# A change to a kernel

A Trainium2 kernel in Tile. Each change is traced through the code before it is run; then its result is given, and at the end why.

## The inputs

From the reference program:

~~~python
D_MODEL = 2048
BATCH = 1
SEQ = 256
DEPTH = 1
LRU_WIDTH = D_MODEL
LRU_HEADS = 16
LRU_HEAD_DIM = LRU_WIDTH // LRU_HEADS
CONV_W = 4
LRU_C = 8.0
HEAD_DIM = 128
N_Q_HEADS = 16
N_KV_HEADS = 4
GQA_GROUP = N_Q_HEADS // N_KV_HEADS
WINDOW = 128
ATTN_WIDTH = N_Q_HEADS * HEAD_DIM
KV_WIDTH = N_KV_HEADS * HEAD_DIM
N_BRANCHES = 2
C_IN = 2 * LRU_WIDTH + ATTN_WIDTH + 2 * KV_WIDTH + N_BRANCHES * D_MODEL
SPLITS = tuple(np.cumsum([LRU_WIDTH, LRU_WIDTH, ATTN_WIDTH, KV_WIDTH, KV_WIDTH]).tolist())
FFN_HIDDEN = int(math.ceil(8 * D_MODEL / 3 / 256) * 256)
N_MOD = 6
EPS = 1e-6
kernel_name = "hybrid_rglru_swa_sink_adaln_block"
_drawn_inputs = setup_inputs
def setup_inputs(seed: int = 0) -> dict:
    key = jax.random.key(seed)
    ks = jax.random.split(key, 24)
    f32 = jnp.float32
    def nrm(k, shape, scale):
        return jax.random.normal(k, shape, f32) * scale
    a0 = jax.random.uniform(ks[11], (DEPTH, LRU_WIDTH), f32, 0.9, 0.999)
    p0 = a0 ** (1.0 / LRU_C)
    lru_lambda = jnp.log(p0) - jnp.log1p(-p0)
    return {
        "x": nrm(ks[0], (BATCH, SEQ, D_MODEL), 1.0),
        "c": nrm(ks[1], (BATCH, D_MODEL), 1.0),
        "ada_w": nrm(ks[2], (DEPTH, D_MODEL, N_MOD * D_MODEL), D_MODEL ** -0.5),
        "ada_b": nrm(ks[3], (DEPTH, N_MOD * D_MODEL), 0.01),
        "norm1_g": 1.0 + nrm(ks[4], (DEPTH, D_MODEL), 0.02),
        "w_in": nrm(ks[5], (DEPTH, D_MODEL, C_IN), D_MODEL ** -0.5),
        "b_in": nrm(ks[6], (DEPTH, C_IN), 0.01),
        "conv_w": nrm(ks[7], (DEPTH, CONV_W, LRU_WIDTH), CONV_W ** -0.5),
        "conv_b": nrm(ks[8], (DEPTH, LRU_WIDTH), 0.01),
        "lru_wa": nrm(ks[9], (DEPTH, LRU_HEADS, LRU_HEAD_DIM, LRU_HEAD_DIM), LRU_HEAD_DIM ** -0.5),
        "lru_ba": nrm(ks[10], (DEPTH, LRU_WIDTH), 0.01),
        "lru_wx": nrm(ks[12], (DEPTH, LRU_HEADS, LRU_HEAD_DIM, LRU_HEAD_DIM), LRU_HEAD_DIM ** -0.5),
        "lru_bx": nrm(ks[13], (DEPTH, LRU_WIDTH), 0.01),
        "lru_lambda": lru_lambda,
        "sinks": nrm(ks[14], (DEPTH, N_Q_HEADS), 0.5),
        "w_lru_out": nrm(ks[15], (DEPTH, LRU_WIDTH, D_MODEL), LRU_WIDTH ** -0.5),
        "w_attn_out": nrm(ks[16], (DEPTH, ATTN_WIDTH, D_MODEL), ATTN_WIDTH ** -0.5),
        "w_o": nrm(ks[17], (DEPTH, D_MODEL, D_MODEL), D_MODEL ** -0.5),
        "norm2_g": 1.0 + nrm(ks[18], (DEPTH, D_MODEL), 0.02),
        "w_ffn_in": nrm(ks[19], (DEPTH, D_MODEL, 2 * FFN_HIDDEN), D_MODEL ** -0.5),
        "w_ffn_out": nrm(ks[20], (DEPTH, FFN_HIDDEN, D_MODEL), FFN_HIDDEN ** -0.5),
        "final_g": 1.0 + nrm(ks[21], (D_MODEL,), 0.02),
    }
def setup_inputs(seed=0):
    import zlib
    import numpy as np
    out = dict(_drawn_inputs(seed))
    spreads = {}
    factors = {'ada_b': 2.782,
     'norm1_g': 4.259,
     'b_in': 4.816,
     'conv_b': 5.821,
     'lru_ba': 40.35,
     'lru_bx': 27.97,
     'sinks': 7.97,
     'norm2_g': 4.583,
     'final_g': 7.701}
    for name, (base, spread) in spreads.items():
        noise = np.random.default_rng([zlib.crc32(name.encode()), seed]).standard_normal(out[name].shape)
        drawn = base * np.exp(spread * noise) if base else spread * noise
        out[name] = __import__('jax').numpy.asarray(drawn.astype(out[name].dtype))
    for name, factor in factors.items():
        out[name] = (out[name] * factor).astype(out[name].dtype)
    return out
~~~

## The kernel

This version passes the check below. Parts that the changes do not touch are left out, as marked.

~~~python
import math
from contextlib import ExitStack
import concourse.bass as bass
import concourse.tile as tile
from concourse import mybir
from concourse.masks import make_identity
from concourse._compat import with_exitstack
F32 = mybir.dt.float32
F32R = mybir.dt.float32r
AF = mybir.ActivationFunctionType
ALU = mybir.AluOpType
AX = mybir.AxisListType
PSUM = bass.MemoryType.PSUM
P = 128
D = 2048
S = 256
NK = D // P
HID = 5632
NH = HID // P
EPS = 1e-6
NEG = -1.0e30
QK = 128 ** -0.5
CH = 1024
V_C, V_N1, V_N2 = 0, 16, 32
V_BIN = 48
V_CW = V_BIN + 88
V_CB = V_CW + 64
V_BA, V_BX, V_LAM = V_CB + 16, V_CB + 32, V_CB + 48
V_ADA = V_CB + 64
V_SINK = V_ADA + 96
NV = V_SINK + 16
SL_U, SL_LG, SL_Q, SL_K, SL_V, SL_GL, SL_GA = 0, 4, 8, 12, 13, 14, 18
ADA_T = (0, 1, 2, 3, 4)
PIECES = ((0, 3), (3, 7), (7, 11), (11, 16))
AHEAD, N_HI, N_LO, N_ADA, N_B4 = 6, 4, 3, 2, 23
SLACK = 1.5
T_PE, T_DVE, T_ACT, T_DMA = 2.62 / 1024, 1.13 / 1024, 0.95 / 1024, 1.46 / 1024
@with_exitstack
def hybrid_layer(
    ctx: ExitStack, tc, vecs, x_t, c_row, ada_t, ada_g, w_in, bv_row, lru_w, w_lru, w_att, w_o,
    w_f1, w_f2a, w_f2b, w_f2c, fg_row, out,
):
    nc = tc.nc
    ctx.enter_context(tc.manual_schedule())
    const = ctx.enter_context(tc.tile_pool(name="const", bufs=1))
    wp = ctx.enter_context(tc.tile_pool(name="wp", bufs=1))
    hp = ctx.enter_context(tc.tile_pool(name="hp", bufs=2))
    bp = ctx.enter_context(tc.tile_pool(name="bp", bufs=N_B4))
    ap_ = ctx.enter_context(tc.tile_pool(name="ap", bufs=1))
    sp = ctx.enter_context(tc.tile_pool(name="sp", bufs=2))
    ps_w = ctx.enter_context(tc.tile_pool(name="ps_w", bufs=4, space=PSUM))
    ps_m = ctx.enter_context(tc.tile_pool(name="ps_m", bufs=4, space=PSUM))
    dp = ctx.enter_context(tc.tile_pool(name="dp", bufs=1, space=bass.MemoryType.DRAM))
    used = {"b4": 0, "m": 0}
    room = {"b4": N_B4 - 1, "m": 4}
    def free(b4=0, m=0):
        used["b4"] -= b4
        used["m"] -= m
    def b4(name, dt=F32, shape=(4, S)):
        used["b4"] += 1
        return bp.tile([P, *shape], dt, tag="b4", name=name)
    def wtile(name):
        return ps_w.tile([P, 2, S], F32, tag="w", name=name)
    def mtile(name):
        used["m"] += 1
        return ps_m.tile([P, 512], F32, tag="m", name=name)
    def f32(ap):
        return ap.bitcast(F32)
    def rows(t):
        return slice(t * P, (t + 1) * P)
    c_ = [b4(f"c{i}", F32, (CH,)) for i in range(2)]
    for i in range(2):
        nc.sync.dma_start(c_[i][0:1, :], c_row[:, i * CH:(i + 1) * CH])
    vec = const.tile([P, NV], F32, name="vec")
    nc.sync.dma_start(vec, vecs)
    def load_x(name):
        ts = []
        for q in range(4):
            t = b4(f"{name}{q}")
            nc.sync.dma_start(t, x_t[:, 4 * q:4 * q + 4, :])
            ts.append(t)
        return ts
    xT = load_x("xT")
    ones = const.tile([P, P], F32, name="ones")
    nc.vector.memset(ones, 1.0)
    cact = const.tile([P, NK], F32, name="cact")
    nc.scalar.activation(cact, vec[:, V_C:V_C + NK], AF.Silu)
    crow = ap_.tile([P, D], F32, tag="pal", name="crow")
    for i in range(4):
        ps = mtile(f"c_ps{i}")
        nc.tensor.matmul(
            ps, lhsT=ones[0:1, :], rhs=c_[i // 2][0:1, (i % 2) * 512:(i % 2 + 1) * 512], start=True, stop=True
        )
        nc.scalar.activation(crow[:, i * 512:(i + 1) * 512], ps, AF.Silu)
    free(b4=2, m=4)
    ident = const.tile([P, P], F32, name="ident")
    make_identity(nc, ident)
    mask = const.tile([P, 256], F32, name="mask")
    nc.vector.memset(mask, 0.0)
    nc.gpsimd.affine_select(
        out=mask[:, 0:P], in_=mask[:, 0:P], compare_op=ALU.is_gt, fill=NEG, base=0,
        pattern=[[1, P]], channel_multiplier=-1,
    )
    nc.gpsimd.affine_select(
# ... lines 105 to 107 left out
    eps_t = const.tile([P, 1], F32, name="eps_t")
    nc.vector.memset(eps_t, EPS)
    clock = {"pe": 0.0, "dve": 0.0, "act": 0.0, "dma": 0.0}
    def charge(dve=0.0, act=0.0):
        clock["dve"] = max(clock["dve"], clock["pe"]) + dve
        clock["act"] = max(clock["act"], clock["pe"]) + act
    def load_time(cols):
        clock["dma"] = max(clock["dma"], clock["pe"]) + cols * T_DMA
        return clock["dma"] + 2
    posts = []
    sides = []
    def run_posts():
        for g in list(posts):
            try:
                charge(*next(g))
            except StopIteration:
                posts.remove(g)
    class Side:
        def __init__(self, gen, most=1):
            self.gen, self.most = gen, most
            self.cost = next(gen)
        def fits(self):
            c = self.cost
            return all(n == 0 or used[k] + n <= room[k] for k, n in zip(("b4", "m"), c[2:4])) and (len(c) < 5 or c[4]())
        def advance(self, force=False):
            if self.cost is None or not (force or self.fits()):
                return False
            charge(*self.cost[:2])
            self.cost = next(self.gen, None)
            return True
        def finish(self):
            while self.cost is not None:
                if not self.advance():
                    clock["pe"] += 1
    def run_sides(end):
        for s in sides:
            for _ in range(s.most):
                if s.cost is None:
                    break
                if max(clock["dve"], clock["pe"]) + s.cost[0] > end + SLACK:
                    if s.fits():
                        return
                    break
                if max(clock["act"], clock["pe"]) + s.cost[1] > end + SLACK or not s.advance():
                    break
    items = []
    live = {}
    at = {"load": 0, "hi": 0, "lo": 0}
    def do_load(i):
        src, cols = items[i][0], items[i][1]
        raw = wp.tile([P, CH], F32, tag="raw", name=f"raw{i}", bufs=AHEAD - 1)
        nc.sync.dma_start(raw[:, :cols], src)
        live[i] = [raw, None, None, load_time(cols)]
    def do_hi(i):
        cols, keep = items[i][1], items[i][4]
        if keep:
            hi = b4(f"hi{i}", F32R, (CH,))
        else:
            hi = wp.tile([P, CH], F32R, tag="hi", name=f"hi{i}", bufs=N_HI)
        nc.scalar.copy(hi[:, :cols], live[i][0][:, :cols])
        clock["act"] = max(clock["act"], live[i][3])
        charge(0, cols * T_ACT)
        live[i][1], live[i][3] = hi, clock["act"]
    def do_lo(i):
        cols, keep = items[i][1], items[i][4]
        if keep:
            lo = b4(f"lo{i}", F32R, (CH,))
        else:
            lo = wp.tile([P, CH], F32R, tag="lo", name=f"lo{i}", bufs=N_LO)
        raw, hi = live[i][0], live[i][1]
        nc.vector.tensor_tensor(lo[:, :cols], raw[:, :cols], f32(hi[:, :cols]), op=ALU.subtract)
        clock["dve"] = max(clock["dve"], live[i][3])
        charge(cols * T_DVE, 0)
        live[i][2], live[i][3] = lo, clock["dve"]
        live[i][0] = None
    def upto(what, fn, n):
        while at[what] < min(n, len(items)):
            fn(at[what])
            at[what] += 1
    def step(i):
        _, cols, mm, post, _, weight = items[i]
        run_posts()
        upto("load", do_load, i + AHEAD)
        upto("hi", do_hi, i + N_HI)
        upto("lo", do_lo, i + N_LO)
        _, hi, lo, t = live.pop(i)
        clock["pe"] = max(clock["pe"], t)
        end = clock["pe"] + cols * T_PE * weight
        mm(hi, lo)
        run_sides(end)
        clock["pe"] = end
        if post is not None:
            posts.append(post())
    def mm3(ps, l, r, start, stop):
        (lh, ll), (rh, rl) = l, r
        nc.tensor.matmul(ps, lhsT=lh, rhs=rh, start=start, stop=False, skip_group_check=True)
        nc.tensor.matmul(ps, lhsT=lh, rhs=rl, start=False, stop=False, skip_group_check=True)
        nc.tensor.matmul(ps, lhsT=ll, rhs=rh, start=False, stop=stop, skip_group_check=True)
    def add_slab(slab, name, act, k0, k1, post, in_rows=False, before=None):
        banks = []
        def products(a, b):
            def go(hi, lo):
                if a == k0:
                    if before is not None:
                        before()
                    banks.extend(wtile(f"{name}_{k0}_{i}") for i in range(2))
                for kt in range(a, b):
                    first, last = kt == k0, kt == k1 - 1
                    ah, al = act(kt)
                    c0 = (kt - a) * 512
                    if in_rows:
                        w = (hi[:, c0:c0 + 512], lo[:, c0:c0 + 512])
                        for t in range(2):
                            mm3(
                                banks[t].rearrange("p j n -> p (j n)"), (ah[:, rows(t)], al[:, rows(t)]), w, first, last
                            )
                    else:
                        for f in range(4):
                            cs = slice(c0 + f * P, c0 + (f + 1) * P)
                            mm3(
                                banks[f // 2][:, f % 2, :], (hi[:, cs], lo[:, cs]), (ah, al), first and f % 2 == 0, last
                            )
            return go
        for a in range(k0, k1, 2):
            b = min(a + 2, k1)
            items.append((
                slab[:, a * 512:b * 512], (b - a) * 512, products(a, b), (lambda: post(banks)) if b == k1 else None,
                False, 1,
            ))
    modc = const.tile([P, 6, NK], F32, name="modc")
    def ada_cols(todo, first=()):
        got = {}
        def fetch(i):
            if i < len(first):
                raws = first[i]
            elif i < len(todo):
                raw = wp.tile([P, D], F32, tag="araw", name=f"aw{todo[i][0]}_{todo[i][1]}", bufs=N_ADA)
                nc.sync.dma_start(raw, ada_t[ADA_T.index(todo[i][0]), todo[i][1]])
                raws = [raw]
            else:
                return
            got[i] = raws, load_time(D)
        yield 0, 0
        for i in range(N_ADA - 1):
            fetch(i)
        for i, (m, kt) in enumerate(todo):
            yield D * T_DVE + 0.1, 0, 0, 0, lambda: got[i][1] < clock["pe"] + 1.5
            fetch(i + N_ADA - 1)
            raws = got.pop(i)[0]
            v = V_ADA + m * NK + kt
            start, dst = vec[:, v:v + 1], modc[:, m, kt:kt + 1]
            n = D // len(raws)
            for j, r in enumerate(raws):
                nc.vector.tensor_tensor_reduce(
                    out=r, in0=r, in1=crow[:, j * n:(j + 1) * n], op0=ALU.mult, op1=ALU.add, scale=1.0,
                    scalar=start, accum_out=dst,
                )
                start = dst
            if m in (1, 4):
                g = (V_N1 if m == 1 else V_N2) + kt
                nc.vector.scalar_tensor_tensor(dst, dst, 1.0, vec[:, g:g + 1], op0=ALU.add, op1=ALU.mult)
            if m == 0:
                yield from modulated(kt)
    h_hi = hp.tile([P, NK, S], F32R, tag="h", name="h_hi")
    h_lo = hp.tile([P, NK, S], F32R, tag="h", name="h_lo")
    def hact(kt):
        while kt not in h_done:
            if not ada.advance():
                clock["pe"] += 1
        return h_hi[:, kt, :], h_lo[:, kt, :]
    normed = {}
    def x_norm(q, rx):
        nc.vector.tensor_tensor(xT[q], xT[q], rx.unsqueeze(1).broadcast_to([P, 4, S]), op=ALU.mult)
        normed[q] = True
    h_done = set()
    def modulated(kt):
        q = kt // 4
        if q not in normed:
            yield 1.13, 0
            x_norm(q, rx)
        yield 0, 0.9
        tj = sp.tile([P, S], F32, tag="t2", name=f"hx{kt}")
        nc.scalar.activation(
            tj, xT[q][:, kt % 4, :], AF.Identity, bias=modc[:, 0, kt:kt + 1], scale=modc[:, 1, kt:kt + 1],
        )
        nc.scalar.copy(h_hi[:, kt, :], tj)
        yield 0.33, 0
        nc.vector.tensor_tensor(h_lo[:, kt, :], tj, f32(h_hi[:, kt, :]), op=ALU.subtract)
        h_done.add(kt)
        if len(h_done) == NK:
            free(b4=4)
    START = [s + g for g in range(4) for s in (SL_U, SL_LG)] + [SL_K, SL_V] + list(range(SL_Q, SL_Q + 4))
    ready = set()
    acc = {}
    def start_post(i, s):
        def post(banks):
            if i == 0:
                acc[s] = b4(f"acc{s}")
            a = acc[s]
            if i > 0:
                for b in range(2):
                    a2 = a[:, 2 * b:2 * b + 2, :]
                    nc.vector.tensor_tensor(a2, banks[b], a2, op=ALU.add)
                yield 1.2, 0
            elif s == SL_V:
                for b in range(2):
                    nc.vector.tensor_tensor(
                        a[:, 2 * b:2 * b + 2, :], banks[b], bvb.rearrange("p (j n) -> p j n", n=S), op=ALU.add
                    )
                yield 1.2, 0
            else:
                for f in range(4):
                    v = V_BIN + 4 * s + f
                    nc.scalar.activation(a[:, f, :], banks[f // 2][:, f % 2, :], AF.Identity, bias=vec[:, v:v + 1])
                yield 0, 1.6
            if i == 0 and s == SL_V:
                free(b4=1)
            if i == len(PIECES) - 1:
                ready.add(s)
        return post
    def piece_ready(i):
        k0, k1 = PIECES[i]
        def before():
            if i == len(PIECES) - 1:
                sides[:0] = mix
        return before
    for i, (k0, k1) in enumerate(PIECES):
        for s in START:
            add_slab(
                w_in[s], f"wi{s}", hact, k0, k1, start_post(i, s), s == SL_V,
                piece_ready(i) if s == START[0] else None,
            )
    items[1], items[2] = items[2], items[1]
    bcs = {}
    def ada_rows():
        got = []
        def fetch(c):
            if c < NK:
                raw = wp.tile([P, D], F32, tag="araw", name=f"ag{c}", bufs=N_ADA)
                nc.sync.dma_start(raw, ada_g[c])
                got.append((raw, load_time(D)))
        yield 0, 0
        fetch(0)
        pa = ap_.tile([P, D], F32, tag="pal", name="pa")
        for kt in range(NK):
            yield D * T_DVE, 0, 0, 0, lambda: got[kt][1] < clock["pe"] + 1.5
            fetch(kt + 1)
            raw = got[kt][0]
            if kt == 0:
                nc.vector.tensor_scalar(pa, raw, cact[:, 0:1], None, op0=ALU.mult)
            else:
                nc.vector.scalar_tensor_tensor(pa, raw, cact[:, kt:kt + 1], pa, op0=ALU.mult, op1=ALU.add)
        for c in range(4):
            yield 0.6, 0
            b = V_ADA + 5 * NK + 4 * c
            dg = sp.tile([P, 4, P], F32, tag="t2", name=f"dg{c}")
            nc.vector.tensor_tensor(
                dg, ident.unsqueeze(1).broadcast_to([P, 4, P]), vec[:, b:b + 4].unsqueeze(2).broadcast_to([P, 4, P]),
                op=ALU.mult,
            )
            yield 0, 0, 0, 1
            pb = mtile(f"pb{c}")
            cs = slice(c * 512, (c + 1) * 512)
            nc.tensor.matmul(pb, lhsT=ones, rhs=pa[:, cs], start=True, stop=False)
            nc.tensor.matmul(pb, lhsT=ones, rhs=dg.rearrange("p j n -> p (j n)"), start=False, stop=True)
            yield 0, 0.55
            nc.scalar.copy(pa[:, cs], pb)
            free(m=1)
        bcs[5] = pa
    nsp = const.tile([P, NK], F32, name="nsp")
    psp = const.tile([P, NK], F32, name="psp")
    def decay(_):
        lam = vec[:, V_LAM:V_LAM + NK]
        e_ = sp.tile([P, NK], F32, tag="sm", name="e_")
        z_ = sp.tile([P, NK], F32, tag="sm2", name="z_")
        w_ = sp.tile([P, NK], F32, tag="sm3", name="w_")
# ... lines 384 to 386 left out
        yield 0, 1.5
        nc.scalar.activation(z_, z_, AF.Exp, scale=-1.0)
        yield 1, 0
        nc.vector.tensor_scalar(w_, z_, 2.0, None, op0=ALU.add)
        nc.vector.reciprocal(w_, w_)
        nc.vector.tensor_tensor(z_, z_, w_, op=ALU.mult)
        nc.vector.tensor_tensor(w_, z_, z_, op=ALU.mult)
        nc.vector.memset(nsp, 1.0 / 19.0)
        for n in (17, 15, 13, 11, 9, 7, 5, 3, 1):
            if n in (15, 9, 3):
                yield 1, 0
            nc.vector.tensor_tensor(nsp, nsp, w_, op=ALU.mult)
            nc.vector.tensor_scalar(nsp, nsp, 1.0 / n, None, op0=ALU.add)
        yield 1, 0
        nc.vector.tensor_tensor(nsp, nsp, z_, op=ALU.mult)
        nc.vector.tensor_scalar(e_, e_, 0.0, None, op0=ALU.max)
        nc.vector.scalar_tensor_tensor(psp, nsp, 2.0, e_, op0=ALU.mult, op1=ALU.add)
        nc.vector.tensor_scalar(nsp, psp, -8.0, None, op0=ALU.mult)
        nc.vector.tensor_scalar(psp, psp, 8.0, None, op0=ALU.mult)
        ready.add("decay")
    y_hi, y_lo = {}, {}
    def lru(g):
        yield 0, 0, 4, 0, lambda: {SL_U + g, SL_LG + g, "decay"} <= ready
        u, gate = acc[SL_U + g], acc[SL_LG + g]
        lw = b4(f"lw{g}", F32, (2, 4, P))
        uc, r, ig = b4(f"uc{g}"), b4(f"r{g}"), b4(f"ig{g}")
        nc.sync.dma_start(lw, lru_w[g])
        for j in range(4):
            if j % 2 == 0:
                yield 2.4, 0
            h = 4 * g + j
            cw = lambda k: vec[:, V_CW + 16 * k + h:V_CW + 16 * k + h + 1]
            nc.vector.tensor_scalar(
                uc[:, j, :], u[:, j, :], cw(3), vec[:, V_CB + h:V_CB + h + 1], op0=ALU.mult, op1=ALU.add
            )
            for k in range(3):
# ... lines 423 to 426 left out
        waiting = []
        def sigmoids():
            for ps, dst, i, vb in waiting:
                for j in range(2):
                    h = 4 * g + 2 * i + j
                    nc.scalar.activation(dst[:, 2 * i + j, :], ps[:, j, :], AF.Sigmoid, bias=vec[:, vb + h:vb + h + 1])
            waiting.clear()
            free(m=2)
        for i in range(2):
# ... lines 436 to 438 left out
            for w, dst, vb in ((0, r, V_BA), (1, ig, V_BX)):
                ps = mtile(f"lr{g}{w}{i}").rearrange("p (j n) -> p j n", n=S)
                for j in range(2):
# ... lines 442 to 444 left out
                    )
                waiting.append((ps, dst, i, vb))
        free(b4=1)
        yield 0, 1.4
# ... lines 449 to 470 left out
        free(b4=5)
# ... lines 472 to 476 left out
        free(b4=1)
        y_hi[g], y_lo[g] = yh, yl
    at_hi, at_lo = {}, {}
    def attention(g):
# ... lines 481 to 485 left out
        for blk in range(2):
# ... lines 487 to 509 left out
            mx = sp.tile([P, 4], F32, tag="mx", name=f"mx{g}{blk}")
            nm = sp.tile([P, 4], F32, tag="nm", name=f"nm{g}{blk}")
            den = sp.tile([P, 4], F32, tag="den", name=f"den{g}{blk}")
            es = sp.tile([P, 4], F32, tag="es", name=f"es{g}{blk}")
# ... lines 514 to 535 left out
            for kb in range(blk + 1):
                pT = sp.tile([P, 512], F32, tag="t2", name=f"pT{g}{blk}{kb}")
# ... lines 538 to 551 left out
        free(b4=2)
        at_hi[g], at_lo[g] = oh, ol
    def mixers(todo):
        for f, g in todo:
            yield from f(g)
    gl, ga, m_hi, m_lo = {}, {}, {}, {}
    def gate_post(s, i, to):
        def post(banks):
            dst = b4(f"gate{s}")
            for f in range(4):
                b = V_BIN + 4 * s + f
                nc.scalar.activation(dst[:, f, :], banks[f // 2][:, f % 2, :], AF.Sigmoid, bias=vec[:, b:b + 1])
            to[i] = dst
            yield 0, 1.8
        return post
    def lru_post(s):
        def post(banks):
            if s == 3:
                free(b4=8)
            for i in range(2):
                a2 = gl[s][:, 2 * i:2 * i + 2, :]
                nc.vector.tensor_tensor(a2, banks[i], a2, op=ALU.mult)
            yield 1.2, 0
        return post
# ... lines 576 to 592 left out
    def force(g):
        return any([m.advance() for m in mix])
    def of(his, los, until=None):
        def act(kt):
            g = kt // 4
            while until is not None and g not in los:
                assert until(g), (used, [x.cost for x in mix])
            while until is None and g not in los:
                run_posts()
            return his[kt // 4][:, kt % 4, :], los[kt // 4][:, kt % 4, :]
        return act
# ... lines 604 to 613 left out
    x1d = dp.tile([S, D], F32, name="x1d")
# ... lines 615 to 638 left out
    def x_first():
        ada.finish()
    for s in range(4):
        add_slab(w_o[s], f"wo{s}", mact, 0, NK, o_post(s), before=x_first if s == 3 else None)
    def rows_of(s, t):
        pt = mtile(f"ptx{s}{t}")
        for j in range(4):
            nc.tensor.transpose(pt[:, j * P:(j + 1) * P], x1T[s][:, j, rows(t)], ident)
        return pt
    def rows_out(s, t, pt):
        xr = b4(f"xr{s}{t}", F32, (512,))
        nc.scalar.copy(xr, pt)
        nc.sync.dma_start(x1d[rows(t), s * 512:(s + 1) * 512], xr)
        free(b4=1, m=1)
    h2 = {}
    def second_norm():
# ... lines 655 to 659 left out
        hh = h2["hi"] = hp.tile([P, NK, S], F32R, tag="h", name="h2_hi")
        hl = h2["lo"] = hp.tile([P, NK, S], F32R, tag="h", name="h2_lo")
        ps = mtile("r2_ps")[:, 0:S]
# ... lines 663 to 665 left out
        sq = b4("sq3")
# ... lines 667 to 675 left out
        nc.scalar.activation(r2, ps, AF.Sqrt, bias=eps_t, scale=1.0 / D)
        nc.vector.reciprocal(r2, r2)
        free(m=1)
# ... lines 679 to 682 left out
        def scaled(p):
            for kt in (2 * p, 2 * p + 1):
                xk = x1T[kt // 4][:, kt % 4, :]
                nc.vector.scalar_tensor_tensor(xk, xk, modc[:, 4, kt:kt + 1], r2, op0=ALU.mult, op1=ALU.mult)
        def high(p):
            for kt in (2 * p, 2 * p + 1):
                nc.scalar.activation(
                    hh[:, kt, :], x1T[kt // 4][:, kt % 4, :], AF.Identity, bias=modc[:, 3, kt:kt + 1]
                )
        def low(p):
            for kt in (2 * p, 2 * p + 1):
                nc.vector.scalar_tensor_tensor(
                    hl[:, kt, :], x1T[kt // 4][:, kt % 4, :], modc[:, 3, kt:kt + 1], f32(hh[:, kt, :]),
                    op0=ALU.add, op1=ALU.subtract,
                )
        def rest():
            pts = []
            for p in range(NK // 2):
                if p < 4:
                    rows_out(2 + p // 2, p % 2, rows_of(2 + p // 2, p % 2))
                for stage, ahead in ((low, 1), (scaled, 3), (high, 2)):
                    if p + ahead < NK // 2:
                        stage(p + ahead)
                yield 1.33, 1.4
# ... lines 707 to 716 left out
    def gate_f_post(s):
        def post(banks):
            sg = silu[s] = b4(f"sg{s}")
            for i in range(2):
                nc.scalar.activation(sg[:, 2 * i:2 * i + 2, :], banks[i], AF.Silu)
            yield 0, 1.1
        return post
# ... lines 724 to 743 left out
    def last_first():
        ada_ffn.finish()
        x2 = fin["x2"] = hp.tile([P, 2, D], F32, tag="h", name="x2")
        fin["fg"] = hp.tile([P, D], F32, tag="h", name="fgb")
        fin["ss"] = const.tile([P, 2, 4], F32, name="ss3")
        for n in range(3):
            for t in range(2):
                pool, tag = ((ps_w, "w"), (ps_m, "m"))[n // 2]
                fin[t, n] = pool.tile([P, 512], F32, tag=tag, name=f"pf{t}{n}")
    def fetch_last():
        yield 0, 0
        nc.sync.dma_start(fin["fg"], fg_row.partition_broadcast(P))
        for t in range(2):
            yield 0, 0
            nc.sync.dma_start(fin["x2"][:, t, :], x1d[rows(t), :])
    def out_products(jobs, t2=(0, 1), hold=None, after=None):
        def go(hi, lo):
            if hold is not None:
                hold.extend((hi, lo, j) for j in jobs)
# ... lines 763 to 765 left out
            for t in t2:
                for kt in sorted({j[0] for j in jobs}):
                    ah, al = fact(kt)
                    mine = [j for j in jobs if j[0] == kt]
                    for k, (l, w) in enumerate(((ah, hi), (ah, lo), (al, hi))):
                        for _, n, c0 in mine:
                            if (t, n) not in fin:
                                fin[t, n] = mtile(f"pl{t}")
                            nc.tensor.matmul(
                                fin[t, n], lhsT=l[:, rows(t)], rhs=w[:, c0:c0 + 512],
                                start=kt == 0 and k == 0, stop=kt == NH - 1 and k == 2,
                            )
            if after is not None:
                after()
        return go
    def residual(t, n):
        x2, ds_ = fin["x2"][:, t, n * 512:(n + 1) * 512], slice(n * 512, (n + 1) * 512)
        y = sp.tile([P, 512], F32, tag="t2", name=f"y{t}{n}")
        nc.vector.tensor_tensor(y, fin[t, n], bcs[5][:, ds_], op=ALU.mult)
        nc.vector.tensor_tensor(x2, y, x2, op=ALU.add)
        yield
        nc.scalar.activation(y, x2, AF.Square, accum_out=fin["ss"][:, t, n:n + 1])
    def first_blocks():
        for n in range(3):
            for t in range(2):
                g = residual(t, n)
                next(g)
                yield 1.2, 0
                next(g, None)
                yield 0, 0.7
        for t in range(2):
            x2 = fin["x2"][:, t, :3 * 512]
            nc.vector.tensor_tensor(x2, x2, fin["fg"][:, :3 * 512], op=ALU.mult)
            yield 1.7, 0
    for kt in range(0, NH, 2):
        for i in range(2):
            items.append((w_f2a[kt + i], CH, out_products([(kt + i, 0, 0), (kt + i, 1, 512)]), None, False, 1))
        items.append((
            w_f2b[kt // 2], CH, out_products([(kt, 2, 0), (kt + 1, 2, 512)]),
            first_blocks if kt == NH - 2 else None, False, 1,
        ))
    N_HOLD = 4
    held = []
    def finish(t):
        for _ in residual(t, 3):
            pass
        st = sp.tile([P, 1], F32, tag="st", name=f"st3{t}")
        nc.vector.tensor_reduce(st, fin["ss"][:, t, :], axis=AX.X, op=ALU.add)
        r = sp.tile([P, 1], F32, tag="r3", name=f"r3{t}")
        nc.scalar.activation(r, st, AF.Sqrt, bias=eps_t, scale=1.0 / D)
        nc.vector.reciprocal(r, r)
        x2, fg, o = fin["x2"][:, t, :], fin["fg"], out[rows(t), :]
        nc.scalar.activation(x2[:, :1024], x2[:, :1024], AF.Copy, scale=r)
        nc.sync.dma_start(o[:, :1024], x2[:, :1024])
        nc.vector.scalar_tensor_tensor(x2[:, 1536:], x2[:, 1536:], r, fg[:, 1536:], op0=ALU.mult, op1=ALU.mult)
        nc.vector.tensor_scalar(x2[:, 1024:1536], x2[:, 1024:1536], r, None, op0=ALU.mult)
        nc.sync.dma_start(o[:, 1024:], x2[:, 1024:])
    def last_rows():
        for hi, lo, j in held:
            out_products([j], (1,))(hi, lo)
    for kt in range(0, NH, 2):
        late = kt >= NH - 2 * N_HOLD
        items.append((
            w_f2c[kt // 2], CH,
            out_products(
                [(kt, 3, 0), (kt + 1, 3, 512)], (0,) if late else (0, 1), held if late else None,
                last_rows if kt == NH - 2 else None,
            ),
            None, late, 0.5 if late else 1,
        ))
    todo = iter([(decay, 0)] + [(f, g) for f in (lru, attention) for g in range(4)])
    mix = [Side(mixers(todo)) for _ in range(2)]
    ada_ffn = Side(ada_rows())
    cols = [(m, kt) for kt in range(NK) for m in (1, 0)] + [(m, kt) for m in (2, 4, 3) for kt in range(NK)]
    first = []
    for i in range(4):
        parts = []
        for j in range(2):
            n = 2 * i + j
            r = wp.tile([P, CH], F32, tag="raw", name=f"af{n}", bufs=AHEAD - 1) if n < 5 else b4(f"af{n}", F32, (CH,))
            nc.sync.dma_start(r, ada_t[ADA_T.index(cols[i][0]), cols[i][1], :, j * CH:(j + 1) * CH])
            parts.append(r)
        first.append(parts)
    upto("load", do_load, AHEAD - 1)
    ada = Side(ada_cols(cols, first), 2)
    sides.append(ada)
    sqx = []
    for q in range(4):
        sq = b4(f"sqx{q}")
        nc.scalar.activation(sq, xT[q], AF.Square)
        sqx.append(sq)
    rx_ps = mtile("rx_ps")[:, 0:S]
    for kt in range(NK):
        nc.tensor.matmul(rx_ps, lhsT=ones, rhs=sqx[kt // 4][:, kt % 4, :], start=kt == 0, stop=kt == NK - 1)
    rx = const.tile([P, S], F32, name="rx")
    nc.scalar.activation(rx, rx_ps, AF.Sqrt, bias=eps_t, scale=1.0 / D)
    free(b4=7, m=1)
    ada.advance(True)
    ada.advance(True)
    nc.vector.reciprocal(rx, rx)
    x_norm(0, rx)
    while 0 not in h_done:
        ada.advance(True)
    upto("hi", do_hi, N_HI - 1)
    while 1 not in h_done:
        ada.advance(True)
    bvb = b4("bvb", F32, (512,))
    nc.sync.dma_start(bvb, bv_row.partition_broadcast(P))
    clock.update(pe=0.0, dve=0.0, act=0.0, dma=0.0)
    for i in range(len(items)):
        step(i)
    finish(0)
    finish(1)
def _layout(i):
    import numpy as np
    f = lambda n: np.asarray(i[n])
    col = lambda v: v.reshape(-1, P).T
    def slabs(w):
        n = w.shape[1] // 512
        return w.reshape(NK, P, n, 512).transpose(2, 1, 0, 3).reshape(n, P, NK * 512)
    def pairs(w):
        return w.reshape(NH // 2, 2, P, 512).transpose(0, 2, 1, 3).reshape(NH // 2, P, CH)
    ada_w, ada_b = f("ada_w")[0], f("ada_b")[0]
    vecs = np.concatenate(
        [col(f("c")[0]), col(f("norm1_g")[0]), col(f("norm2_g")[0]), col(f("b_in")[0])]
        + [col(f("conv_w")[0, k]) for k in range(4)]
        + [col(f("conv_b")[0]), col(f("lru_ba")[0]), col(f("lru_bx")[0]), col(f("lru_lambda")[0]), col(ada_b)]
        + [np.broadcast_to(f("sinks")[0], (P, 16))],
        axis=1,
    )
    a_t = np.stack([ada_w[:, m * D:(m + 1) * D].T.reshape(NK, P, D) for m in ADA_T])
    lru = np.stack([f("lru_wa")[0], f("lru_wx")[0]]).reshape(2, 4, 4, P, P).transpose(1, 3, 0, 2, 4)
    w2 = f("w_ffn_out")[0]
    made = {
        "vecs": vecs, "x_t": f("x")[0].T.reshape(NK, P, S).transpose(1, 0, 2), "c_row": f("c"), "ada_t": a_t, "ada_g": ada_w[:, 5 * D:].reshape(NK, P, D),
        "w_in": slabs(f("w_in")[0]), "bv_row": f("b_in")[0, 6656:7168], "lru_w": lru,
        "w_lru": slabs(f("w_lru_out")[0]), "w_att": slabs(f("w_attn_out")[0]), "w_o": slabs(f("w_o")[0]),
        "w_f1": slabs(f("w_ffn_in")[0]), "w_f2a": w2[:, :CH].reshape(NH, P, CH),
        "w_f2b": pairs(w2[:, CH:CH + 512]), "w_f2c": pairs(w2[:, CH + 512:]),
        "fg_row": f("final_g"),
    }
    return {k: np.ascontiguousarray(v) for k, v in made.items()}
def kernel(**inputs):
    import concourse.bacc as _bacc
    from concourse.bass_utils import run_bass_kernel_spmd as _run
    nc = _bacc.Bacc("TRN2", target_bir_lowering=False, num_devices=1)
    arrays, args = {}, []
    for name, a in _layout(inputs).items():
        arrays[f"in_{name}_dram"] = a
        args.append(
            nc.dram_tensor(f"in_{name}_dram", a.shape, mybir.dt.from_np(a.dtype), kind="ExternalInput").ap()
        )
    args.append(nc.dram_tensor("out_dram", (S, D), F32, kind="ExternalOutput").ap())
    with tile.TileContext(nc) as tc:
        hybrid_layer(tc, *args)
    r = _run(nc, [arrays], core_ids=[0])
    return r.results[0]["out_dram"].reshape(1, S, D)
~~~

## The check

Each version is built for the chip and then run in the instruction-level simulator with its race detector on. The run must end, and the outputs must be finite and agree with the reference within bounds. A version can fail by a data race, a semaphore race, a deadlock, NaN or inf, wrong values, a read of memory that it has not written, or a refusal by the build. The simulator fills memory that was never written with NaN and refuses most reads of bytes that still belong to an earlier tile. Tile gives a tile its slot at its first write; tiles of one tag take their slots in the order in which the code first writes them, while other ready work may be reordered; a deadlock over slots is found when the kernel is built.

## Change 1, to the kernel above

~~~diff
--- before.py
+++ after.py
@@ -32,8 +32,10 @@
 SL_U, SL_LG, SL_Q, SL_K, SL_V, SL_GL, SL_GA = 0, 4, 8, 12, 13, 14, 18
 ADA_T = (0, 1, 2, 3, 4)
 PIECES = ((0, 3), (3, 7), (7, 11), (11, 16))
-AHEAD, N_HI, N_LO, N_ADA, N_B4 = 6, 4, 3, 2, 23
-SLACK = 1.5
+AHEAD, N_HI, N_LO, N_ADA, N_B4 = 6, 4, 3, 4, 23
+SLACK, LATE = 2.0, 1.5
+SPARE = (22, 22)
+N_FIRST = 4
 T_PE, T_DVE, T_ACT, T_DMA = 2.62 / 1024, 1.13 / 1024, 0.95 / 1024, 1.46 / 1024
 @with_exitstack
 def hybrid_layer(
@@ -235,67 +237,82 @@
                 False, 1,
             ))
     modc = const.tile([P, 6, NK], F32, name="modc")
-    def ada_cols(todo, first=()):
-        got = {}
-        def fetch(i):
-            if i < len(first):
-                raws = first[i]
-            elif i < len(todo):
-                raw = wp.tile([P, D], F32, tag="araw", name=f"aw{todo[i][0]}_{todo[i][1]}", bufs=N_ADA)
-                nc.sync.dma_start(raw, ada_t[ADA_T.index(todo[i][0]), todo[i][1]])
-                raws = [raw]
+    class Halves:
+        def __init__(self, srcs):
+            self.srcs, self.got, self.n, self.own = srcs, [], 0, 0
+            self.spare = lambda: False
+        def fetch(self):
+            while self.n < len(self.srcs):
+                if self.own < N_ADA:
+                    t = wp.tile([P, CH], F32, tag="araw", name=f"aw{self.n}", bufs=N_ADA)
+                    self.own += 1
+                    kind = "own"
+                elif self.spare():
+                    t = b4(f"aw{self.n}", F32, (CH,))
+                    kind = "b4"
+                else:
+                    return
+                nc.sync.dma_start(t, self.srcs[self.n])
+                self.n += 1
+                self.got.append((t, kind, load_time(CH)))
+        def here(self):
+            return bool(self.got) and self.got[0][2] < clock["pe"] + LATE
+        def take(self):
+            t, kind, _ = self.got.pop(0)
+            if kind == "own":
+                self.own -= 1
             else:
-                return
-            got[i] = raws, load_time(D)
+                free(b4=1)
+            return t
+    cols_done = set()
+    def ada_cols(todo, halves):
         yield 0, 0
-        for i in range(N_ADA - 1):
-            fetch(i)
-        for i, (m, kt) in enumerate(todo):
-            yield D * T_DVE + 0.1, 0, 0, 0, lambda: got[i][1] < clock["pe"] + 1.5
-            fetch(i + N_ADA - 1)
-            raws = got.pop(i)[0]
+        for m, kt in todo:
             v = V_ADA + m * NK + kt
             start, dst = vec[:, v:v + 1], modc[:, m, kt:kt + 1]
-            n = D // len(raws)
-            for j, r in enumerate(raws):
+            for j in range(2):
+                if not halves.got:
+                    halves.fetch()
+                yield CH * T_DVE + 0.1, 0, 0, 0, halves.here
+                r = halves.take()
                 nc.vector.tensor_tensor_reduce(
-                    out=r, in0=r, in1=crow[:, j * n:(j + 1) * n], op0=ALU.mult, op1=ALU.add, scale=1.0,
+                    out=r, in0=r, in1=crow[:, j * CH:(j + 1) * CH], op0=ALU.mult, op1=ALU.add, scale=1.0,
                     scalar=start, accum_out=dst,
                 )
                 start = dst
+                halves.fetch()
             if m in (1, 4):
                 g = (V_N1 if m == 1 else V_N2) + kt
                 nc.vector.scalar_tensor_tensor(dst, dst, 1.0, vec[:, g:g + 1], op0=ALU.add, op1=ALU.mult)
-            if m == 0:
-                yield from modulated(kt)
+            cols_done.add((m, kt))
     h_hi = hp.tile([P, NK, S], F32R, tag="h", name="h_hi")
     h_lo = hp.tile([P, NK, S], F32R, tag="h", name="h_lo")
     def hact(kt):
         while kt not in h_done:
-            if not ada.advance():
+            if not hmod.advance() and not ada.advance():
                 clock["pe"] += 1
         return h_hi[:, kt, :], h_lo[:, kt, :]
-    normed = {}
-    def x_norm(q, rx):
+    normed = set()
+    h_done = set()
+    def x_norm(q):
         nc.vector.tensor_tensor(xT[q], xT[q], rx.unsqueeze(1).broadcast_to([P, 4, S]), op=ALU.mult)
-        normed[q] = True
-    h_done = set()
-    def modulated(kt):
-        q = kt // 4
-        if q not in normed:
-            yield 1.13, 0
-            x_norm(q, rx)
-        yield 0, 0.9
-        tj = sp.tile([P, S], F32, tag="t2", name=f"hx{kt}")
-        nc.scalar.activation(
-            tj, xT[q][:, kt % 4, :], AF.Identity, bias=modc[:, 0, kt:kt + 1], scale=modc[:, 1, kt:kt + 1],
-        )
-        nc.scalar.copy(h_hi[:, kt, :], tj)
-        yield 0.33, 0
-        nc.vector.tensor_tensor(h_lo[:, kt, :], tj, f32(h_hi[:, kt, :]), op=ALU.subtract)
-        h_done.add(kt)
-        if len(h_done) == NK:
-            free(b4=4)
+        normed.add(q)
+    def modulated():
+        for kt in range(NK):
+            q = kt // 4
+            if q not in normed:
+                yield 1.13, 0
+                x_norm(q)
+            yield 0, 0.9, 0, 0, lambda: {(0, kt), (1, kt)} <= cols_done
+            tj = sp.tile([P, S], F32, tag="t2", name=f"hx{kt}")
+            nc.scalar.activation(
+                tj, xT[q][:, kt % 4, :], AF.Identity, bias=modc[:, 0, kt:kt + 1], scale=modc[:, 1, kt:kt + 1],
+            )
+            nc.scalar.copy(h_hi[:, kt, :], tj)
+            yield 0.33, 0
+            nc.vector.tensor_tensor(h_lo[:, kt, :], tj, f32(h_hi[:, kt, :]), op=ALU.subtract)
+            h_done.add(kt)
+        free(b4=4)
     START = [s + g for g in range(4) for s in (SL_U, SL_LG)] + [SL_K, SL_V] + list(range(SL_Q, SL_Q + 4))
     ready = set()
     acc = {}
@@ -330,6 +347,7 @@
         def before():
             if i == len(PIECES) - 1:
                 sides[:0] = mix
+                halves.spare = lambda: False
         return before
     for i, (k0, k1) in enumerate(PIECES):
         for s in START:
@@ -340,23 +358,19 @@
     items[1], items[2] = items[2], items[1]
     bcs = {}
     def ada_rows():
-        got = []
-        def fetch(c):
-            if c < NK:
-                raw = wp.tile([P, D], F32, tag="araw", name=f"ag{c}", bufs=N_ADA)
-                nc.sync.dma_start(raw, ada_g[c])
-                got.append((raw, load_time(D)))
+        got = Halves([ada_g[kt, :, j * CH:(j + 1) * CH] for kt in range(NK) for j in range(2)])
         yield 0, 0
-        fetch(0)
+        got.fetch()
         pa = ap_.tile([P, D], F32, tag="pal", name="pa")
         for kt in range(NK):
-            yield D * T_DVE, 0, 0, 0, lambda: got[kt][1] < clock["pe"] + 1.5
-            fetch(kt + 1)
-            raw = got[kt][0]
-            if kt == 0:
-                nc.vector.tensor_scalar(pa, raw, cact[:, 0:1], None, op0=ALU.mult)
-            else:
-                nc.vector.scalar_tensor_tensor(pa, raw, cact[:, kt:kt + 1], pa, op0=ALU.mult, op1=ALU.add)
+            for j in range(2):
+                yield CH * T_DVE, 0, 0, 0, got.here
+                raw, p = got.take(), pa[:, j * CH:(j + 1) * CH]
+                if kt == 0:
+                    nc.vector.tensor_scalar(p, raw, cact[:, 0:1], None, op0=ALU.mult)
+                else:
+                    nc.vector.scalar_tensor_tensor(p, raw, cact[:, kt:kt + 1], p, op0=ALU.mult, op1=ALU.add)
+                got.fetch()
         for c in range(4):
             yield 0.6, 0
             b = V_ADA + 5 * NK + 4 * c
@@ -837,18 +851,16 @@
     mix = [Side(mixers(todo)) for _ in range(2)]
     ada_ffn = Side(ada_rows())
     cols = [(m, kt) for kt in range(NK) for m in (1, 0)] + [(m, kt) for m in (2, 4, 3) for kt in range(NK)]
-    first = []
-    for i in range(4):
-        parts = []
-        for j in range(2):
-            n = 2 * i + j
-            r = wp.tile([P, CH], F32, tag="raw", name=f"af{n}", bufs=AHEAD - 1) if n < 5 else b4(f"af{n}", F32, (CH,))
-            nc.sync.dma_start(r, ada_t[ADA_T.index(cols[i][0]), cols[i][1], :, j * CH:(j + 1) * CH])
-            parts.append(r)
-        first.append(parts)
-    upto("load", do_load, AHEAD - 1)
-    ada = Side(ada_cols(cols, first), 2)
-    sides.append(ada)
+    halves = Halves([
+        ada_t[ADA_T.index(m), kt, :, j * CH:(j + 1) * CH] for m, kt in cols for j in range(2)
+    ])
+    ada = Side(ada_cols(cols, halves), 3)
+    hmod = Side(modulated(), 2)
+    sides.extend((hmod, ada))
+    for n, w in ((4, 1), (8, 2), (12, AHEAD - 1)):
+        halves.spare = lambda: halves.n < n
+        halves.fetch()
+        upto("load", do_load, w)
     sqx = []
     for q in range(4):
         sq = b4(f"sqx{q}")
@@ -859,16 +871,21 @@
         nc.tensor.matmul(rx_ps, lhsT=ones, rhs=sqx[kt // 4][:, kt % 4, :], start=kt == 0, stop=kt == NK - 1)
     rx = const.tile([P, S], F32, name="rx")
     nc.scalar.activation(rx, rx_ps, AF.Sqrt, bias=eps_t, scale=1.0 / D)
-    free(b4=7, m=1)
-    ada.advance(True)
-    ada.advance(True)
+    free(b4=4, m=1)
+    halves.spare = lambda: used["b4"] < SPARE[len(acc) > 0]
+    for _ in range(N_FIRST):
+        ada.advance(True)
     nc.vector.reciprocal(rx, rx)
-    x_norm(0, rx)
+    x_norm(0)
+    while (0, 0) not in cols_done:
+        ada.advance(True)
     while 0 not in h_done:
+        hmod.advance(True)
+    upto("hi", do_hi, N_HI - 1)
+    while (0, 1) not in cols_done:
         ada.advance(True)
-    upto("hi", do_hi, N_HI - 1)
     while 1 not in h_done:
-        ada.advance(True)
+        hmod.advance(True)
     bvb = b4("bvb", F32, (512,))
     nc.sync.dma_start(bvb, bv_row.partition_broadcast(P))
     clock.update(pe=0.0, dve=0.0, act=0.0, dma=0.0)
~~~

### Trace

1. The diff, in order.
 - Constants: `N_ADA` goes from 2 to 4. `SLACK` becomes 2.0, and `LATE`, `SPARE = (22, 22)` and `N_FIRST = 4` are new.
 - `Halves` replaces `fetch`: half rows of [P, 1024] go into tag `araw` (4 slots), with overflow into tag `b4` (23 slots).
 - `ada_cols` reduces halves and records `cols_done`. `modulated` becomes one generator over all kt. `normed` becomes a set and `x_norm` takes only `q`.
 - `piece_ready` also switches off `spare`.
 - `ada_rows` uses `Halves` over `ada_g`.
 - The start-up code creates `halves`, `ada` and `hmod`, prefetches in three rounds, and frees 4 b4 tiles instead of 7.

2. Space. `araw` was 2 tiles of [P, 2048] fp32, 16 KiB per partition. It is now 4 of [P, 1024], also 16 KiB. `b4` keeps 23 slots of 4 KiB. The total does not grow.

3. Shapes and sources. `ada_t` is [5, 16, 128, 2048], so `ada_t[.., kt, :, j*CH:(j+1)*CH]` is [128, 1024] and matches `t`. `ada_g[kt, :, ...]` has the same shape. The reduction uses `crow[:, j * CH:(j + 1) * CH]`, the matching half. `start` is the bias column for j=0 and `dst` for j=1, so half 1 adds onto half 0's sum, and the chain is intact. All operands are fp32 in SBUF on VectorE, and Tile orders the read of `dst` after its write.

4. Are halves taken in the order of their columns? `srcs` runs over `cols` and then j; `ada_cols` walks `todo` and then j; `got.pop(0)` is first in, first out. Half 0 is (1,0) j=0 and half 3 is (0,0) j=1. At the tail, an empty `got` leads to `fetch()`. Since `take` has already lowered `own` or `used`, an own slot exists whenever `got` is empty. The same holds in `ada_rows`, whose `spare` is always False: four halves in flight, 32 in all.

5. Prefetch rounds. With n=4, four own halves are loaded and `halves.n < 4` stops the loop. With n=8 and then 12, four b4 halves are added each time. With xT, `used["b4"]` is 4+8=12. The four `sqx` make 16, and `free(b4=4, m=1)` brings it back to 12. The late-bound `n` in the lambda is used only inside its own round and is replaced afterwards. This count is right.

6. Filling under `SPARE`. The first take (half 0, own) refills own with #12, then b4 with #13 to #22, so used is 22. Takes 1 to 3 refill own with #23 to #25. Takes 4 to 7 are b4 and are replaced by #26 to #29. `bvb` makes 23, exactly the slot count.

7. Does the main loop go over 23? Half 8 was stamped 18.06 and half 11 22.44, before `clock.update` zeroed the clocks. Step 0 ends near pe 14.0 and step 1 near 21.3, with no take, because dve (about 24.9) is past the limit. In step 2, `hact(2)` takes halves 8 to 11: used goes 22, then 21 refilled to 22, ending at 22. Step 3's `run_posts` makes `acc[s]` for the first slab: 23. Step 3's side limit is about 28.8 against dve 33.3, so nothing is taken. Step 4 makes the second `acc`: 24 live tiles against 23 slots.

8. Is that overshoot a cycle? The second acc's ScalarE write needs a b4 release, the earliest being the reduce of half 13, which is written later. That reduce needs only its DMA, `crow` and `modc`, all independent of acc. In code order, however, `do_lo(7)` stands before that reduce on VectorE and needs `do_hi(7)`, which stands behind the acc write on ScalarE. With strict code order on both queues this would be a cycle. Tile may place other ready work ahead, and hi 7 or the reduce of halves 12 and 13 is such work. The data dependences alone form no cycle. What `manual_schedule()` does to this is not printed, so a deadlock is possible here but not established.

9. Now `modulated`, starting with its construction. `hmod = Side(modulated(), 2)` runs `self.cost = next(gen)` at once. `normed` is empty then, so the generator enters `if q not in normed:` with kt=0, q=0 and stops at `yield 1.13, 0`, already inside the branch.

10. Start-up then runs `x_norm(0)`, which multiplies xT[0] in place by rx and does `normed.add(0)`. Next, `while 0 not in h_done: hmod.advance(True)` resumes the generator after the yield. Its next line is `x_norm(q)` with q=0. The test is not repeated, and `x_norm` has no guard of its own. So xT[0] is multiplied by rx a second time.

11. Did the old code avoid this? There `modulated(kt)` was entered by `yield from` only after the (0, 0) column had been reduced, later than `x_norm(0, rx)`, so `q not in normed` was false. For q=1 to 3 in the new code only the generator calls `x_norm`, so each of those is scaled once. The fault is confined to kt 0 to 3.

12. How large is it? rx is 1/sqrt(mean x² + eps) per token over 2048 unit normals. The mean square spreads by sqrt(2/2048), about 3.1%, so rx differs from 1 by about 1.6% per token. A quarter of the features of h carry that extra factor into every `w_in` product (u, gates, q, k, v). Both `h_hi` and `h_lo` come from the same wrong `tj`, so the split cannot correct it. The kernel spends three products per matmul in `mm3` to keep nearly fp32 accuracy, which suggests bounds far below this. The values stay finite, and Tile orders the two in-place multiplications, so there is no race.

13. Remaining places. `hmod` frees xT (`free(b4=4)`) after kt 15, following the last read. `hact` advances `hmod` first and then `ada`; a gate that is not met falls through to `ada`, so the Python loop makes progress. `pa` shares tag `pal` with `crow`, and `last_first` uses `ada_ffn.finish()`; neither changes. `halves.spare = lambda: False` runs before the last piece's first products and only stops b4 overflow.

14. Weighing. The second scaling of xT[0] happens on every schedule. The slot overshoot of step 7 would come earlier, at the build, but needs strict queue order to close into a cycle. The expected result is a finished run with finite but wrong outputs, with a build-time deadlock as the main alternative.

Verdict before the run: it gives wrong values (chance of passing: 5 in 100).

### Result

The version deadlocked.

~~~text
DeadlockException: Deadlock detected!
Tile acc4_388 (needed by I-389, InstActivation from kernel.py::338) is waiting for a slot of tag 'b4' of pool 'bp' (bufs=23); all of that tag's slots are held by acc0_365, aw13_202, aw14_204, aw15_206, aw16_208, aw17_210, aw18_212, aw19_214, aw20_216, aw21_218, aw22_220, aw26_246, aw27_249, aw28_253, aw29_256, aw30_340, aw31_344, aw32_347, bvb_262, xT0_89, xT1_91, xT2_93, xT3_95.
Tile aw33_444 (needed by I-445, InstDMACopy from kernel.py::255) is waiting for a slot of tag 'araw' of pool 'wp' (bufs=4); all of that tag's slots are held by aw12_200, aw23_223, aw24_227, aw25_232.
Tile wi5_0_0_457 (needed by I-459, InstMatmult from kernel.py::205) is waiting for a slot of tag 'w' of pool 'ps_w' (bufs=4); all of that tag's slots are held by wi1_0_0_399, wi1_0_1_400, wi4_0_0_306, wi4_0_1_307.
If the tiles on a line above must be live at the same time, raise bufs= for their tag or give some of them another tag.
  line 936, in kernel: with tile.TileContext(nc) as tc:
~~~

## Trying a fix

Step 7 found this: `acc4_388` is the 24th live `b4` tile; the 23 holders are `acc0_365`, `bvb_262`, four xT and 17 halves. Strict order closes step 8's cycle; `aw33_444` and `wi5_0_0_457` wait behind it. Step 10's second scaling is mended too.

~~~diff
--- before.py
+++ after.py
@@ -320,4 +320,6 @@
         def post(banks):
             if i == 0:
+                while used["b4"] >= N_B4:
+                    ada.advance(True)
                 acc[s] = b4(f"acc{s}")
             a = acc[s]
@@ -877,5 +879,4 @@
         ada.advance(True)
     nc.vector.reciprocal(rx, rx)
-    x_norm(0)
     while (0, 0) not in cols_done:
         ada.advance(True)
~~~

Before each `acc`, the loop writes reduces until 22 tiles or fewer are live, so the slot it needs is released by earlier code. Fourteen accs, four xT and `bvb` make 19, so the loop ends. Without the start-up call, `hmod` scales `xT[0]` once, after `rx` exists. The left-out users of `b4` in the last piece remain the main risk, though `spare` is off there and few halves remain. A pass is likely. Chance of passing: 83 in 100.

The patched version passed the check.

The run confirms the two edits together: the build ends and the outputs agree, in the simulator only, with no run on a chip. The loop cures the slot fault. It gives up some freedom: when `b4` is full, reductions are written ahead of an accumulator by `ada.advance(True)`, past the `halves.here` gate. Removing `x_norm(0)` was not tested alone. `gate_post` also takes a `b4` tile without a check.

## Why change 1 failed

The deciding rule comes from the message together with the code: the live tiles of a tag may not exceed its slots when the next release is queued behind the write that waits for it.

Before the change, the borrowed `b4` halves were reduced before the main loop. Four xT, `bvb` and the fourteen accumulators then needed at most 19 of 23 slots, so the unchecked allocation in `start_post` was safe.

On a chip. The build stops while the instructions are being ordered, so no program exists and nothing reaches a chip.

The trace in hindsight. Steps 6 and 7 counted correctly. The error is in step 8, "Tile may place other ready work ahead", and the finished run that step 14 expects rests on it. It assumed, without checking, that hi 7 could overtake the `acc` write, or the reductions of halves 12 and 13 `do_lo(7)`. The kernel opens with `ctx.enter_context(tc.manual_schedule())`, which suggests that the written order is kept. Step 8 named it but left it undecided. The message shows aw12 still held although its reduction needs nothing from acc4, which fits kept order. Step 8 had already written out the closing cycle, and a build failure precedes any value.

Steps 9 to 12 found a second, real fault in the code: xT[0] is scaled twice. Its effect was not run. The patched version does not have it: it drops the direct `x_norm(0)` and lets `hmod.advance(True)` do the scaling once.

To carry over. When a prefetcher borrows slots from a shared tag, count its held tiles plus every other tile of that tag that may be live at the same time against `bufs`, and look hardest at allocations without a gate. Under a manual schedule, follow the written order on each engine from the waiting write to the release it needs before assuming that ready work can overtake.
